# A change to a kernel

A Trainium2 kernel in raw Bass. Each change is traced through the code before it is run; then its result is given, and at the end why.

## The inputs

From the reference program:

~~~python
D_MODEL = 1024
BATCH = 1
SEQ = 2048
DEPTH = 1
DEC_BATCH = 1
DEC_SEQ = 32
PAST_LEN = 1024
CHUNK = 64
MIX_WIDTH = D_MODEL
D_POOL = MIX_WIDTH // 2
POOL_WINDOWS = (2, 4, 8, 16)
POOL_GROUPS = len(POOL_WINDOWS)
POOL_GC = D_POOL // POOL_GROUPS
POOL_HIST = max(POOL_WINDOWS) - 1
D_ATTN = MIX_WIDTH - D_POOL
HEAD_DIM = 64
N_HEADS = D_ATTN // HEAD_DIM
N_KV_HEADS = 2
KV_GROUP = N_HEADS // N_KV_HEADS
N_IDX_HEADS = 8
D_IDX = 32
TOPK_MAX = 256
Q_BLOCK = 128
NUM_BUCKETS = 32
MAX_DISTANCE = 1024
EPS = 1e-6
ATTN_SCALE = HEAD_DIM ** -0.5
INDEX_SCALE = (D_IDX ** -0.5) * (N_IDX_HEADS ** -0.5)
_IN_SIZES = (D_POOL, D_POOL, N_HEADS * HEAD_DIM, N_KV_HEADS * HEAD_DIM, N_KV_HEADS * HEAD_DIM,
             N_IDX_HEADS * D_IDX, D_IDX, N_IDX_HEADS, D_ATTN)
IN_COLS = sum(_IN_SIZES)
_SPLITS = tuple(int(s) for s in np.cumsum(_IN_SIZES)[:-1])
kernel_name = "hybrid_pool_dsa_streaming_step"
_drawn_inputs = setup_inputs
def setup_inputs(seed: int = 0) -> dict:
    key = jax.random.key(seed)
    ks = jax.random.split(key, 16)
    f32 = jnp.float32
    return {
        "x_prompt": jax.random.normal(ks[0], (BATCH, SEQ, D_MODEL), f32),
        "x_sample": jax.random.normal(ks[1], (DEC_BATCH, DEC_SEQ, D_MODEL), f32),
        "cache_k": jax.random.normal(ks[2], (DEPTH, DEC_BATCH, PAST_LEN, N_KV_HEADS, HEAD_DIM), f32),
        "cache_v": jax.random.normal(ks[3], (DEPTH, DEC_BATCH, PAST_LEN, N_KV_HEADS, HEAD_DIM), f32),
        "cache_kidx": jax.random.normal(ks[4], (DEPTH, DEC_BATCH, PAST_LEN, D_IDX), f32),
        "state_pool": jax.random.normal(ks[5], (DEPTH, DEC_BATCH, POOL_HIST, D_POOL), f32),
        "rel_bias": 0.5 * jax.random.normal(ks[6], (NUM_BUCKETS, N_HEADS), f32),
        "g_pre": 1.0 + 0.01 * jax.random.normal(ks[7], (DEPTH, D_MODEL), f32),
        "w_in": jax.random.normal(ks[8], (DEPTH, D_MODEL, IN_COLS), f32) * D_MODEL ** -0.5,
        "w_pool": jax.random.normal(ks[9], (DEPTH, POOL_GROUPS, POOL_GC, POOL_GC), f32) * POOL_GC ** -0.5,
        "pool_scale": 1.0 + 0.01 * jax.random.normal(ks[10], (DEPTH, D_POOL), f32),
        "w_out": jax.random.normal(ks[11], (DEPTH, MIX_WIDTH, D_MODEL), f32) * MIX_WIDTH ** -0.5,
        "g_post": 1.0 + 0.01 * jax.random.normal(ks[12], (DEPTH, D_MODEL), f32),
    }
def setup_inputs(seed=0):
    import zlib
    import numpy as np
    out = dict(_drawn_inputs(seed))
    spreads = {}
    factors = {}
    for name, (base, spread) in spreads.items():
        noise = np.random.default_rng([zlib.crc32(name.encode()), seed]).standard_normal(out[name].shape)
        drawn = base * np.exp(spread * noise) if base else spread * noise
        out[name] = __import__('jax').numpy.asarray(drawn.astype(out[name].dtype))
    for name, factor in factors.items():
        out[name] = (out[name] * factor).astype(out[name].dtype)
    return out
~~~

## The kernel

This version passes the check below. Parts that the changes do not touch are left out, as marked.

~~~python
from contextlib import ExitStack
import numpy as np
import concourse.bass as bass
from concourse import mybir
ALU = mybir.AluOpType
ACT = mybir.ActivationFunctionType
AX = mybir.AxisListType
F32 = mybir.dt.float32
F32R = mybir.dt.float32r
BF16 = mybir.dt.bfloat16
F16 = mybir.dt.float16
I32 = mybir.dt.int32
U32 = mybir.dt.uint32
P = 128
D = 1024
DC = D // P
SEQ, DEC, PAST = 2048, 32, 1024
CHUNK = 64
NPT = SEQ // P
ST = NPT
NT = NPT + 1
TOKENS = NT * P
DPOOL, NG = 512, 4
HIST = 15
UOFF = 16
NH, HD, NKV, GRP = 8, 64, 2, 4
NIH, DI = 8, 32
TOPK = 256
NBUCKETS = 32
EPS = 1e-6
ATTN_SCALE = HD ** -0.5
INDEX_SCALE = (DI ** -0.5) * (NIH ** -0.5)
C_U, C_GA, C_Q, C_K, C_V, C_QI, C_KI, C_WI, C_GB = 0, 512, 1024, 1536, 1664, 1792, 2048, 2080, 2088
COLS = 2600
BASE = {"GB": C_GB, "Q": C_Q, "GA": C_GA, "U": C_U}
FIRST_ORDER = [(kind, g) for g in range(4) for kind in ("GB", "Q", "GA", "U")]
LAST_ORDER = [(kind, g) for g in range(4) for kind in ("U", "GA")] + [(kind, g) for g in range(4) for kind in ("GB", "Q")]
GROUP = DC * P
TMW = C_GB - C_K
BIAS_TILES = 6
BIAS_W = BIAS_TILES * P
GLEN = BIAS_W + P - 1
MASKED = -1e30
KEPT = -1.0
UNSEEN = -2.0
LEAST = -3e38
ZOOM_AT = 16
ALL_ROUNDS = 26
EXPONENT = 0x7F800000
INVERSE = float(254 << 23)
MAGIC = float(0x5F3759DF)
EARLY = range(TOPK // P, 8)
SHARED = range(4, 8)
def search_pieces(t):
    first, n = (ZOOM_AT, 1) if t in SHARED else (0, 4)
    return [(r, min(r + n, ALL_ROUNDS)) for r in range(first, ALL_ROUNDS, n)]
BLOCKS = [(0, 4), (4, 4), (8, 4), (12, 2), (14, 3)]
SHARES = {4: [4, 4, 4, 4], 2: [8, 8], 3: [3, 3, 10]}
def key_tiles(t):
    return t + 1 if t < NPT else PAST // P + 1
def place_of(t):
    return t if t < NPT else PAST // P
def score_chunks(t):
    n = key_tiles(t) * P
    return [(a, min(a + 1024, n)) for a in range(0, n, 1024)]
def phase1_steps():
    steps = [("N", 0), ("WT",), ("N", 1)]
    unscaled = list(FIRST_ORDER)
    def scale(n):
        while unscaled and n:
            steps.append(("WG", *unscaled.pop(0)))
            n -= 1
    inside = {}
    pending = []
    found, sharing, closing, seeking, chosen = [], [], [], [], set()
    def spread(k):
        for _ in range(min(k, len(pending))):
            steps.append(pending.pop(0))
    def project(step, left, rounds=2):
        k = -(-len(pending) // left) if left > 0 else 0
        pieces = [pending.pop(0) for _ in range(min(k, len(pending), 2 * DC if step[0] == "TM" else DC))]
# ... lines 82 to 91 left out
    def seek():
        take_up()
        if seeking:
            steps.append(seeking.pop(0))
            if steps[-1][0] == "SM":
                chosen.add(steps[-1][1])
            take_up()
    def free(t):
        return t - 2 < EARLY[0] or t - 2 in chosen
    def take_up():
        while found and found[0] not in SHARED and free(found[0]):
            t = found.pop(0)
            steps.append(("SL", t))
            seeking.extend([("SP", t, *piece) for piece in search_pieces(t)] + [("SM", t)])
# ... lines 106 to 122 left out
    def pool_part():
        while windows:
            steps.append(("PD", *windows[0]))
            short.append(("PL", *windows.pop(0)))
    def transposes(t):
        short.extend(("TR", t, part) for part in range(3))
    def settle():
        while short:
            steps.append(short.pop(0))
    def scores(t):
        return [("I", t, h, c) for c in range(len(score_chunks(t))) for h in range(NIH)] if t >= TOPK // P else []
    for b, (t0, nt) in enumerate(BLOCKS):
        last = b == len(BLOCKS) - 1
# ... lines 136 to 217 left out
def build(nc, A):
    ctx = ExitStack()
    with ctx:
        keep = {}
        def sb(stack, name, shape, dt):
            return stack.enter_context(nc.sbuf_tensor(name, shape, dt))
        def sem(name):
            return ctx.enter_context(nc.semaphore(name))
        def dram(name, shape, dt=F32):
            return nc.dram_tensor(name, shape, dt, kind="Internal").ap()
# ... lines 228 to 238 left out
        loaded = {name: ctx.enter_context(nc.semaphore(name)) for name in ("eb_in", "v_in", "S_in0")}
# ... lines 240 to 243 left out
        loaded |= {name: ctx.enter_context(nc.semaphore(name)) for name in ("qh_in0", "qh_in1", "ql_in0")}
        unit = sb(ctx, "unit", [P, NT], F32)
        banks = [ctx.enter_context(nc.psum_tensor(f"bank{i}", [P, 512], F32)) for i in range(4)]
        wide = [ctx.enter_context(nc.psum_tensor(f"wide{i}", [P, 1024], F32)) for i in range(2)]
# ... lines 248 to 270 left out
    def __init__(self, sb, st, tiles, keys):
        self.above = sb(st, f"above{keys}", [P, keys], BF16)
        self.reach = sb(st, f"reach{keys}", [P, keys], BF16)
        self.cand, self.cnt, self.side, self.room, self.lo, self.hi = (
            sb(st, f"search{keys}_{i}", [P, tiles], F32) for i in range(6))
class Slot:
    def __init__(self, B, i):
        self.above, self.reach = B.above, B.reach
        self.cand, self.cnt, self.side, self.room, self.lo, self.hi = (
            x[:, i:i + 1] for x in (B.cand, B.cnt, B.side, B.room, B.lo, B.hi))
def half_width(r):
    return 2.0 ** -r
def normalise(dve, done, n, B, scores, units):
    for s, unit in zip(scores, units):
        dve.tensor_scalar(s, s, unit, None, ALU.mult).then_inc(done, 1)
    dve.memset(B.cand[:, 0:len(scores)], 0.0).then_inc(done, 1)
    return n + len(scores) + 1
def recentre(dve, done, n, B, scores):
    m = len(scores)
    dve.wait_ge(done, n)
    for i, s in enumerate(scores):
        dve.tensor_scalar(s, s, B.cand[:, i:i + 1], None, ALU.subtract).then_inc(done, 1)
    dve.wait_ge(done, n + m)
    dve.memset(B.cand[:, 0:m], 0.0).then_inc(done, 1)
    return n + m + 1
def halve(dve, done, n, B, scores, first, last):
    m = len(scores)
    for r in range(first, last):
# ... lines 299 to 314 left out
def choose(dve, done, n, B, i, s, parts=(0, 1, 2)):
    def link(ins):
        nonlocal n
        ins.then_inc(done, 1)
        n += 1
    half = half_width(ALL_ROUNDS - 1)
    col = slice(i, i + 1)
    w = s.shape[1]
    dve.wait_ge(done, n)
    if 0 in parts:
        link(dve.tensor_scalar(B.lo[:, col], B.cand[:, col], half, None, ALU.subtract))
        link(dve.tensor_scalar(B.hi[:, col], B.cand[:, col], half, None, ALU.add))
        dve.wait_ge(done, n)
        link(dve.tensor_scalar(B.above[:, 0:w], s, B.hi[:, col], None, ALU.is_gt, ALU.add, accum_out=B.cnt[:, col]))
        link(dve.tensor_scalar(B.reach[:, 0:w], s, B.lo[:, col], None, ALU.is_ge))
        dve.wait_ge(done, n)
        link(dve.tensor_scalar(B.room[:, col], B.cnt[:, col], -1.0, float(TOPK), ALU.mult, ALU.add))
# ... lines 332 to 340 left out
def homes(home):
    EB = home[:, 0:6 * GROUP].rearrange("p (h n) -> p h n", h=NH)
    S0 = home[:, 6 * GROUP:8 * GROUP]
    wout = home[:, 8 * GROUP:16 * GROUP].rearrange("p (c n) -> p c n", c=DC)
    vx = home[:, 16 * GROUP:16 * GROUP + NPT * 3 * HD].rearrange("p (j a d) -> p j a d", j=NPT, a=3)
    ma = home[:, 16 * GROUP + NPT * 3 * HD:16 * GROUP + NPT * 3 * HD + 2 * NG * P]\
        .rearrange("p (i g n) -> p i g n", i=2, g=NG)
    return EB, S0, wout, vx, ma
def load_q_tile(sp, out, part, t, came):
    both = part[:, t].rearrange("(k d) j n -> d k (j n)", k=NKV)
    for half in range(2):
        sp.dma_start(out[half * HD:(half + 1) * HD].rearrange("p k j n -> p k (j n)"), both).then_inc(came, 16)
def phase1(nc, A, sb, sem, identf, identb, k2, home, loaded, unit, xs, first_q, banks, wide, q_dram, gb_dram, ma_dram,
           s_dram, m_dram, g_dram, k_dram):
    steps, inside = phase1_steps()
    in_projection = {piece for pieces in inside.values() for piece in pieces}
    fa, fg, fd, fi = number(steps)
    norm_order = {s[1]: i for i, s in enumerate(x for x in steps if x[0] == "N")}
    pool_order = {s[1:]: i for i, s in enumerate(x for x in steps if x[0] == "PL")}
    with ExitStack() as st:
        WT = home[:, 16 * GROUP:16 * GROUP + DC * TMW].rearrange("p (c n) -> p c n", c=DC)
        WG = {part: home[:, i * GROUP:(i + 1) * GROUP].rearrange("p (c n) -> p c n", c=DC)
              for i, part in enumerate(LAST_ORDER)}
        EB, S0, wout, vx, ma = homes(home)
        rows_at = -(-nc.sbuf_base // 32) * 32
        sb(st, "rows_home", [P, 2 * DPOOL + 8], F32)
        rows = nc.alloc_sbuf_tensor_at("rows", [HIST, 2, DPOOL], F32, offset=rows_at)
        G = nc.alloc_sbuf_tensor_at("G", [NH, GLEN], F32, offset=rows_at)
# ... lines 369 to 386 left out
        S = sb(st, "S", [P, 2, 1024], F32)
# ... lines 388 to 391 left out
        U = sb(st, "U", [P, NG, UOFF + 512], F32)
        win = sb(st, "win", [P, 2, UOFF + 512], F32)
        B = Search(sb, st, 1, key_tiles(EARLY[-1]) * P)
# ... lines 395 to 442 left out
        g_stores = [s for s in steps if s[0] in ("GB", "PL")]
        g_slot = {s: i for i, s in enumerate(g_stores)}
        q_slot = {s: i for i, s in enumerate(x for x in steps if x[0] == "Q")}
        tm_order = {s[1]: i for i, s in enumerate(x for x in steps if x[0] == "TM")}
        scaled_at = {part: k + 1 for k, part in enumerate(FIRST_ORDER)}
        last_block = len(BLOCKS) - 1
        def width(b):
            return BLOCKS[b][1] * P if b < len(BLOCKS) - 1 else 2 * P + DEC
        def span(b):
            return width(b) if b < len(BLOCKS) - 1 else 2 * P + UOFF + DEC
        def place_in_block(t):
            return P * (t - max(t0 for t0, _ in BLOCKS if t0 <= t))
        def index_keys(t):
            return kiT if t < NPT else kiTs
        chunk_order = {(t, c): i for i, (t, c) in enumerate(
            (t, c) for t in range(TOPK // P, NT) for c in range(len(score_chunks(t))))}
        def chunks_to(t):
            return sum(len(score_chunks(u)) for u in range(TOPK // P, t + 1))
        def stores_of(i, n):
            return 16 * len(range(i, n, 2))
        def loads_of(t):
            return 16 * len(range(EARLY[0] + (t - EARLY[0]) % 2, t + 1, 2))
        def shared_by(t, r, part):
            return (1 + 3 * ZOOM_AT) * (t - SHARED[0]) + 1 + 3 * r + part
        with nc.Block() as block:
            @block.sync
            def _(sp):
                def load_x(i, t):
                    if i >= 3:
                        prev = [u for u in norm_order if norm_order[u] == i - 3][0]
                        sp.wait_ge(fa_full, fa["H", prev, 1] + 1)
                    if t == ST:
                        sp.wait_ge(x_zeroed, 1)
                        sp.dma_start(xs[0:DEC, i % 3, :], A["x_sample"][0]).then_inc(x_in[i % 3], 16)
                    else:
                        sp.dma_start(xs[:, i % 3, :], A["x_prompt"][0, t * P:(t + 1) * P, :]).then_inc(x_in[i % 3], 16)
                order = sorted(norm_order, key=norm_order.get)
                load_x(0, order[0])
                sp.dma_start(gpre[:], A["g_pre"]).then_inc(gpre_in, 16)
# ... lines 482 to 488 left out
                load_x(2, order[2])
                for k, part in enumerate(FIRST_ORDER):
                    if k == 2:
                        load_x(3, order[3])
# ... lines 493 to 506 left out
                def load_ck(j):
                    if j >= 2:
                        sp.wait_ge(ck_split, j - 1)
                    sp.dma_start(ck[:, j % 2, 0:NKV * HD], A["cache_k"][0, 0, j * P:(j + 1) * P].rearrange("t k d -> t (k d)"))\
                      .then_inc(ck_in[j % 2], 16)
                    sp.dma_start(ck[:, j % 2, NKV * HD:], A["cache_kidx"][0, 0, j * P:(j + 1) * P])\
                      .then_inc(ck_in[j % 2], 16)
                load_ck(0)
                load_ck(1)
                def store_keys(j):
                    sp.wait_ge(kst_full, j + 1)
                    sp.dma_start(k_dram[:, :, j * P:(j + 1) * P].rearrange("k p n -> p k n"), kst[:, j % 2])\
                      .then_inc(ks_out[j % 2], 16)
# ... lines 520 to 637 left out
            def _(pool):
# ... lines 639 to 649 left out
                for s in steps:
# ... lines 651 to 655 left out
                    elif s[0] == "PD":
                        b, g = s[1:]
                        w = 2 << g
                        T = span(b)
# ... lines 660 to 669 left out
                        step, level = 1, 0
                        while step < w:
                            a = UOFF - (w - 2 * step)
                            dst = win[:, level % 2, :]
# ... lines 674 to 687 left out
                        fin = src[:, UOFF:UOFF + T]
                        pool.tensor_scalar(fin, fin, 1.0 / w, None, ALU.mult).then_inc(win_chain, 1)
                        chain += 1
                        pool.wait_ge(win_chain, chain)
# ... lines 692 to 703 left out
            def _(act):
                def bias_row():
                    act.wait_ge(g_full, 1)
                    act.wait_ge(nfar_done, 1)
                    act.activation(G[:, 0:512], banks[2][0:NH, :], ACT.Exp, bias=nfar[:]).then_inc(g_exp, 1)
                    act.activation(G[:, 512:GLEN], banks[3][0:NH, 0:GLEN - 512], ACT.Exp, bias=nfar[:])\
                       .then_inc(g_exp, 1)
                def store_parts(j):
                    if j >= 2:
                        act.wait_ge(ks_out[j % 2], 16 * (j // 2))
                    return act.activation(kst[:, j % 2].rearrange("p k n -> p (k n)"), banks[3][:, 0:NKV * P], ACT.Copy)\
                              .then_inc(kst_full, 1)
                def turn(k):
                    if k - 1 in low_parts:
                        act.wait_ge(fa_free, k)
                low_parts = {fa[x] for x in steps if x[0] == "Q"}
                norms = rounds = 0
                for s in steps:
# ... lines 722 to 780 left out
                    elif s[0] == "TM":
                        t = s[1]
                        o = tm_order[t]
                        for part, (a, b) in enumerate(((0, 256), (256, 552))):
                            k = fa["TM", t, part]
                            turn(k)
# ... lines 787 to 801 left out
                    elif s[0] == "U":
# ... lines 803 to 808 left out
                        if b == len(BLOCKS) - 1:
                            act.activation(U[:, g, 2 * UOFF + 2 * P:2 * UOFF + 2 * P + DEC], banks[k % 2][:, 2 * P:T], ACT.Copy)
                            T = 2 * P
                        act.activation(U[:, g, UOFF:UOFF + T], banks[k % 2][:, 0:T], ACT.Copy).then_inc(fa_free, 1)
                    elif s[0] in ("GB", "GA"):
                        k = fg[s]
                        T = width(s[1])
# ... lines 816 to 870 left out
            def _(pe):
                def fa_bank(key):
                    k = fa[key]
                    if k >= 2:
                        pe.wait_ge(fa_free, k - 1)
                    return banks[k % 2]
                def fd_bank(key):
                    k = fd[key]
                    if k >= 1:
                        pe.wait_ge(fd_free, k)
                    else:
                        pe.wait_ge(g_exp, 2)
                    return banks[3]
                def contract(out, stationary, moving, pieces=(), by_row_block=None):
                    for c in range(DC):
                        if by_row_block is not None:
                            pe.wait_ge(by_row_block, c + 1)
                        mm = pe.matmul(out, stationary(c), moving(c), start=(c == 0), stop=(c == DC - 1))
                        if c < DC - 1:
                            for piece in pieces[c * len(pieces) // (DC - 1):(c + 1) * len(pieces) // (DC - 1)]:
                                if piece[0] == "I":
                                    score(*piece)
                                else:
                                    aside(*piece)
                    return mm
                def score(_, t, h, c):
                    k = fi["I", t, h, c]
                    a, b = score_chunks(t)[c]
                    if k >= 2:
                        pe.wait_ge(fi_free, k - 1)
                    pe.wait_ge(fd_free, fd["TR", t, 2] + 1)
                    for x in range(a, b, 512):
                        y = min(x + 512, b)
                        mm = pe.matmul(wide[k % 2][:, x - a:y - a], qiT[:, t % 2, h, :], index_keys(t)[:, x:y],
                                       start=True, stop=True)
                    mm.then_inc(fi_full, 1)
                def aside(*s):
# ... lines 908 to 930 left out
                    elif s[0] == "PL":
                        b, g = s[1:]
                        T = width(b)
# ... lines 934 to 937 left out
                        if b == len(BLOCKS) - 1:
                            pe.matmul(bank[:, 2 * P:T], wpool[:, g, :], fin[:, 2 * P + UOFF:2 * P + UOFF + DEC], start=True,
                                      stop=True)
                            T = 2 * P
# ... lines 942 to 947 left out
                for s in steps:
# ... lines 949 to 959 left out
                    elif s[0] == "TM":
                        t = s[1]
                        tt = place_in_block(t)
                        for part, (a, b) in enumerate(((C_K, C_QI), (C_QI, C_GB))):
                            bank = fa_bank(("TM", t, part))
                            pe.wait_ge(fa_free, last_h + 1)
                            pieces = inside[s][part * len(inside[s]) // 2:(part + 1) * len(inside[s]) // 2]
                            contract(bank[:, 0:b - a], lambda c: hT[:, c, tt:tt + P], lambda c: WT[:, c, a - C_K:b - C_K],
                                     pieces, wt_scaled if t == 0 and part == 0 else None).then_inc(fa_full, 1)
                    elif s[0] in ("Q", "GA", "U", "GB"):
                        b, g = s[1:]
                        T = width(b)
# ... lines 972 to 991 left out
                    elif s[0] == "NP":
                        bank = fd_bank(s)
                        last = UOFF + 2 * P + (UOFF + DEC) * s[1]
                        for g in range(NG):
                            pe.wait_ge(fa_free, fa["U", len(BLOCKS) - 1, g] + 1)
                            tr = pe.transpose(bank[0:HIST, g * P:(g + 1) * P], U[:, g, last - HIST:last], identf[:])
                        tr.then_inc(fd_full, 1)
                    elif s[0] in ("TR", "CK", "PL") and s not in in_projection:
# ... lines 1000 to 1003 left out
            def _(dve):
                n = 0
                splits = 0
                def split_high(parts, src):
                    dve.tensor_copy(parts[:, :, 0, :].bitcast(F32R), src).then_inc(dve_chain, 1)
                def split_low(parts, src):
                    return dve.tensor_tensor(parts[:, :, 1, :], src, parts[:, :, 0, :], ALU.subtract)
                for s in steps:
                    if s[0] == "N":
# ... lines 1013 to 1015 left out
                        n = inverse_root(dve, dve_chain, n, small[:, 0:1], small[:, 1:2], small[:, 2:3],
                                         ss[:, t:t + 1], 1.0 / D)
                        dve.tensor_scalar(xs[:, i % 3, :], xs[:, i % 3, :], small[:, 1:2], None, ALU.mult)\
                           .then_inc(h_ready, 1)
                    elif s[0] == "WT":
                        dve.wait_ge(g_full, 1)
                        dve.tensor_scalar(nfar[:], banks[3][0:NH, GLEN - 513:GLEN - 512], -1.0, None, ALU.mult)\
                           .then_inc(nfar_done, 1)
                        dve.wait_ge(gpre_in, 16)
                        for c in range(DC):
                            dve.wait_ge(wt_in[c], 16)
                            dve.tensor_scalar(WT[:, c, :], WT[:, c, :], gpre[:, c:c + 1], None, ALU.mult)\
                               .then_inc(wt_scaled, 1)
                    elif s[0] == "WG":
# ... lines 1030 to 1034 left out
                        if k == 12:
                            dve.wait_ge(small_in, 48)
                            dve.tensor_scalar(pscale[:], pscale[:], 0.5, None, ALU.mult).then_inc(pscale_set, 1)
                    elif s[0] == "TM":
                        t = s[1]
# ... lines 1040 to 1051 left out
                        if o >= 4:
                            dve.wait_ge(s_ready, chunks_to(t - 2))
                        dve.tensor_scalar(wi[:, o % 2, :], kq[:, o % 2, 544:552], INDEX_SCALE, None, ALU.mult)\
                           .then_inc(split_done, 1)
                        n += 3
# ... lines 1057 to 1085 left out
                    elif s[0] in ("GB", "GA"):
                        k = fg[s]
                        T = width(s[1])
# ... lines 1089 to 1102 left out
                    elif s[0] == "SP":
                        _, t, first, last = s
                        w = key_tiles(t) * P
                        row = Se[t % 2][:, 0:w]
                        if first == 0:
                            dve.wait_ge(Se_in[t % 2], loads_of(t))
                            n = normalise(dve, dve_chain, n, B, [row], [unit[:, t:t + 1]])
                        elif first == ZOOM_AT and t in SHARED:
                            dve.wait_ge(shared, shared_by(t, ZOOM_AT, 0))
                            dve.tensor_scalar(B.cand[:], minus[:, t % 2:t % 2 + 1], -1.0, None, ALU.mult)\
                               .then_inc(minus_taken, 1)
                            dve.wait_ge(minus_taken, t - SHARED[0] + 1)
                        n = halve(dve, dve_chain, n, B, [row], first, last)
                    elif s[0] == "SC":
                        _, t, part = s
# ... lines 1118 to 1128 left out
                    elif s[0] == "I":
# ... lines 1130 to 1138 left out
                        if h == 0:
                            dve.tensor_scalar(row, relu[:, k % 2, 0:b - a], w, None, ALU.mult).then_inc(relu_used, 1)
                            continue
                        dve.wait_ge(relu_used, k)
                        dve.scalar_tensor_tensor(row, relu[:, k % 2, 0:b - a], w, row, ALU.mult, ALU.add)\
                           .then_inc(relu_used, 1)
                        if h < NIH - 1:
                            continue
                        last = c == len(score_chunks(t)) - 1
                        dve.wait_ge(relu_used, k + 1)
                        dve.tensor_reduce(peak[:, c:c + 1], row, AX.X, ALU.max, apply_absolute_value=True).then_inc(dve_chain, 1)
                        n += 1
                        dve.wait_ge(dve_chain, n)
                        if not last:
                            dve.memset(small[:, 0:1], 0.0).then_inc(s_ready, 1)
                            continue
                        if c:
                            dve.tensor_tensor(peak[:, 0:1], peak[:, 0:1], peak[:, 1:2], ALU.max).then_inc(dve_chain, 1)
                            n += 1
                            dve.wait_ge(dve_chain, n)
                        dve.tensor_scalar(unit[:, t:t + 1], peak[:, 0:1], 1e-20, None, ALU.max).then_inc(dve_chain, 1)
                        dve.tensor_scalar(small[:, 3:4], peak[:, 0:1], 1e-20, UNSEEN, ALU.max, ALU.mult)\
                           .then_inc(dve_chain, 1)
                        n += 2
                        dve.wait_ge(dve_chain, n)
                        bits = unit[:, t:t + 1].bitcast(I32)
                        dve.tensor_scalar(bits, bits, EXPONENT, None, ALU.bitwise_and).then_inc(dve_chain, 1)
                        n += 1
                        dve.wait_ge(dve_chain, n)
# ... lines 1168 to 1172 left out
def phase2(nc, A, sb, sem, identf, identb, k2, home, loaded, unit, xs, first_q, banks, wide, q_dram, gb_dram, ma_dram,
           s_dram, m_dram, g_dram, k_dram):
    def chunks(t):
        n = key_tiles(t) * P
        return [(a, min(a + 512, n)) for a in range(0, n, 512)]
    def near(t, kt):
        return place_of(t) - kt < BIAS_TILES
    fx, fl, near_count = {}, {}, {}
    n_near = 0
    for t in range(NT):
        for h in range(NH):
            for c in range(len(chunks(t))):
                fx[t, h, c] = len(fx)
        fx[t, "X"] = len(fx)
        for kv in range(NKV):
            for kt in range(key_tiles(t)):
                fl[t, kv, kt] = len(fl)
                n_near += near(t, kt)
                near_count[t, kv, kt] = n_near
    def queries(t):
        return P if t < NPT else DEC
    def jobs(t):
        return [(t, kv, kt) for kv in range(NKV) for kt in range(key_tiles(t))] if 0 <= t < NT else []
    def last_fl(t, kv=NKV - 1):
        return fl[t, kv, key_tiles(t) - 1]
    def last_fx(t):
        return fx[t, NH - 1, len(chunks(t)) - 1]
    def sized(t):
        return [("X", t)] if 0 <= t < NT else []
    max_banks = [banks[0][:], banks[1][:], wide[1][:, 512:1024]]
    def maxima_of(t):
        return [(t, h, c) for h in range(NH) for c in range(len(chunks(t)))] if 0 <= t < NT else []
    NSK = PAST // P + 1
    FIRST = EARLY[-1] + 1
    HALVED = 1 + 3 * ZOOM_AT
    def searched(t):
        return FIRST <= t < NT
    def sslot(t):
        return (t - FIRST) % 3
    def spread(items, first, last):
        return [(first + (last - first) * i / max(len(items), 1), i, x) for i, x in enumerate(items)]
    def in_step(t, *series):
        placed = [(at - t, s, i, x) for s, items in enumerate(series) for at, i, x in items if t <= at < t + 1]
        return [x for *_, x in sorted(placed, key=lambda e: e[:3])]
    def in_order(*series):
        return in_step(0, *(spread(*x) for x in series))
    ACT_SPAN = {FIRST: (0.0, 1.6), FIRST + 1: (1.6, 3.3), FIRST + 2: (3.3, 5.0)}
    DVE_SPAN = {FIRST: (1.7, 3.2), FIRST + 1: (3.4, 4.6), FIRST + 2: (5.0, 5.85)}
    def act_rounds(u):
        pieces = [("N", u)]
        for r in range(ZOOM_AT):
            pieces += [("K", u, r), ("T", u, r)]
        return spread(pieces, *ACT_SPAN.get(u, (u - 4.8, u - 3.8)))
    def dve_rounds(u):
        return spread([("R", u, r) for r in range(ZOOM_AT, ALL_ROUNDS)], *DVE_SPAN.get(u, (u - 3.75, u - 2.15)))\
            + [(u - 2.1, 0, ("C", u)), (u - 1.95, 0, ("W", u))]
    def pe_step(t):
        before = t - 2 if 0 <= t - 2 < NT else None
        outs = [("O", before, i, c) for i in range(2) for c in range(DC)]
        outs = outs if before is not None else []
        return in_order(([("A", *j) for j in jobs(t)], 0.0, 1.0),
                        ([("M", *m) for m in maxima_of(t + 1)], 0.08, 0.78), (sized(t + 1), 0.82, 0.82),
                        (outs[:8], 0.04, 0.46), (outs[8:], 0.54, 0.98))
    def dve_step(t):
        series = [dve_rounds(u) for u in range(FIRST, NT)]
        series += [spread([("M", *m) for m in maxima_of(t + 1)], t + 0.08, t + 0.78)]
        if 0 <= t - 1 < NT:
            series.append([(t + 0.2, 0, ("I", t - 1))])
        if 0 <= t - 3 < NT:
            series.append([(t + 0.5, 0, ("P", t - 3))])
        if 0 <= t + 1 < NT:
            series.append([(t + 0.79, 0, ("L", t + 1)), (t + 0.86, 1, ("S", t + 1))])
        return in_step(t, *series)
    def act_step(t):
        series = [spread([("E", *j) for j in jobs(t)], t, t + 1)] + [act_rounds(u) for u in range(FIRST, NT)]
        if 0 <= t - 2 < NT:
            series.append([(t + 0.5, 0, ("Y", t - 2, 0)), (t + 0.999, 1, ("Y", t - 2, 1))])
        return in_step(t, *series)
    with ExitStack() as st:
        EB, S0, wout, vx, ma = homes(home)
        vxs = sb(st, "vxs", [P, NSK, 3, HD], F32)
        k2s = [sb(st, f"k2s{kv}", [P, NSK * P], F32R) for kv in range(NKV)]
        gpost = sb(st, "gpost", [P, D], F32)
        S1 = sb(st, "S2", [P, 2, SEQ], F32)
        S = [S0, S1[:, 0, :], S1[:, 1, :]]
        B = Search(sb, st, 3, SEQ)
        slots = [Slot(B, i) for i in range(3)]
        spare = sb(st, "spare", [P, 1], F32)
        mask = sb(st, "mask", [P, 3, SEQ], BF16)
        act_junk = sb(st, "act_junk", [P, SEQ], BF16)
        act_sum, act_side = (sb(st, f"act_search{i}", [P, 1], F32) for i in range(2))
        minus_cand = sb(st, "minus_cand", [P, 2], F32)
        enough = sb(st, "enough", [P, NT], F32)
        junk = sb(st, "max_junk", [P, 2, 512], BF16)
        qh = [first_q[0], first_q[1], sb(st, "qh2", [P, NKV, GRP, P], F32R)]
        ql = [first_q[2], sb(st, "ql1", [P, NKV, GRP, P], F32R)]
        gb = sb(st, "gb", [P, 2, 512], F32)
        xr = sb(st, "xr", [P, D], F32)
        E = sb(st, "E", [P, 4, GRP, P], F32)
        shift = sb(st, "shift", [P, 2, NH, P], BF16)
        osum = sb(st, "osum", [P, 2, 512], F32)
        den = sb(st, "den", [P, 2, 512], F32)
        yT = sb(st, "yT", [P, 2, 4, P], F32)
        sq = sb(st, "sq", [P, 512], BF16)
        mxp = sb(st, "mxp", [P, NH, 4], F32)
        nmax = sb(st, "nmax", [P, NH], F32)
        least = sb(st, "least", [P, 1], F32)
        base = sb(st, "base", [P, 2], F32)
        ss2 = sb(st, "ss2", [P, NT, 2], F32)
        root = sb(st, "root", [P, 4], F32)
        osb = sb(st, "osb", [P, 2, D], F32)
        eb_in, v_in = loaded["eb_in"], loaded["v_in"]
        wout_in = sem("wout_in")
        qh_in = [loaded["qh_in0"], loaded["qh_in1"], sem("qh_in2")]
        ql_in = [loaded["ql_in0"], sem("ql_in1")]
        gpost_in = sem("gpost_in")
        vx_set = sem("vx_set")
        S_in = [loaded["S_in0"], sem("S_in1"), sem("S_in2")]
        S_used = sem("S_used")
        mask_in = [sem(f"mask_in{i}") for i in range(3)]
# ... lines 1293 to 1312 left out
        with nc.Block() as block:
            @block.sync
            def _(sp):
                def load_S(t):
                    if not searched(t):
                        return
                    if t >= FIRST + 3:
                        sp.wait_ge(S_used, t - FIRST - 2)
                    n = key_tiles(t) * P
                    sp.dma_start(S[sslot(t)][:, 0:n], s_dram[t, :, 0:n]).then_inc(S_in[sslot(t)], 16)
                def load_mask(t):
                    if t in EARLY:
                        if t >= 3:
                            sp.wait_ge(fl_full, last_fl(t - 3) + 1)
                        n = key_tiles(t) * P
                        sp.dma_start(mask[:, t % 3, 0:n], m_dram[t, :, 0:n]).then_inc(mask_in[t % 3], 16)
                def load_high(t):
                    if t < NT:
                        if t >= 3:
                            sp.wait_ge(fl_full, last_fl(t - 3) + 1)
                        load_q_tile(sp, qh[t % 3][:].bitcast(F32), q_dram[0], t, qh_in[t % 3])
                def load_low(t):
                    if t < NT:
                        if t >= 2:
                            sp.wait_ge(fl_full, last_fl(t - 2) + 1)
                        load_q_tile(sp, ql[t % 2][:].bitcast(F32), q_dram[1], t, ql_in[t % 2])
                load_mask(2)
                load_high(2)
                def load_out_weights(i):
                    sp.dma_start(home[:, (8 + 4 * i) * GROUP:(12 + 4 * i) * GROUP],
                                 A["w_out"][:, 4 * i * GROUP:4 * (i + 1) * GROUP]).then_inc(wout_in, 16)
                for t in range(NT + 3):
# ... lines 1345 to 1359 left out
                    if t == 1:
                        load_S(FIRST + 1)
                        load_S(FIRST + 2)
                        load_out_weights(1)
                        sp.dma_start(gpost[:], A["g_post"].broadcast_to([P, D])).then_inc(gpost_in, 16)
                    if t + 5 >= FIRST + 3:
                        load_S(t + 5)
                    if t >= 3:
# ... lines 1368 to 1392 left out
            def _(pool):
                def mean(t):
                    pool.wait_ge(recip_done, t + 1)
                    n = queries(t)
                    means = osum[:, t % 2, 0:GRP * n]
                    pool.tensor_tensor(means, means, den[:, t % 2, 0:GRP * n], ALU.mult)\
                        .then_inc(mean_done, 1)
                    pool.wait_ge(gb_in[t % 2], 16 * (t // 2 + 1))
                    if t >= 2:
                        pool.wait_ge(o_full, 2 * (t - 1))
                    pool.wait_ge(mean_done, t + 1)
                    pool.tensor_tensor(yT[:, t % 2, :, 0:n], means.rearrange("p (j n) -> p j n", j=GRP),
                                       gb[:, t % 2].rearrange("p (j n) -> p j n", j=GRP)[:, :, 0:n], ALU.mult).then_inc(yT_done, 1)
                def residual(t):
                    r = P if t < NPT else DEC
                    pool.wait_ge(xr_in, 16 * (t + 1))
                    pool.wait_ge(post_done, t + 1)
                    pool.tensor_tensor(osb[0:r, t % 2, :], osb[0:r, t % 2, :], xr[0:r, :], ALU.add)\
                        .then_inc(res_done, 1)
# ... lines 1412 to 1416 left out
                pool.memset(vx[:, :, 1, :], 2.0).then_inc(vx_set, 1)
                for t in range(FIRST, NT):
                    pool.memset(enough[:, t:t + 1], key_tiles(t) * P - 2.0 * TOPK + 1.5).then_inc(enough_set, 1)
                pool.memset(vxs[:], 2.0).then_inc(vx_set, 1)
                pool.wait_ge(eb_in, 16)
                for t in range(NT + 3):
                    todo = jobs(t)
                    for i in range(len(todo) + 1):
                        if i == len(todo) // 3 and 0 <= t - 1 < NT:
# ... lines 1426 to 1439 left out
            def _(act):
                def take_sums(t, kv):
                    act.wait_ge(pv_step, last_fl(t, kv) + 1)
                    if t >= 2:
                        act.wait_ge(yT_done, t - 1)
                    own = slice(kv * HD, (kv + 1) * HD)
                    other = slice((1 - kv) * HD, (2 - kv) * HD)
                    n = GRP * queries(t)
                    act.activation(osum[own, t % 2, 0:n], wide[0][own, kv * 512:kv * 512 + n], ACT.Copy)\
                       .then_inc(sums_out, 1)
                    act.activation(den[own, t % 2, 0:n], wide[0][other, kv * 512:kv * 512 + n], ACT.Copy)\
                       .then_inc(sums_out, 1)
                load_q_tile(act, ql[1][:].bitcast(F32), q_dram[1], 1, ql_in[1])
                def halved_by(t, r, part):
                    return HALVED * (t - FIRST) + 1 + 3 * r + part
                act.wait_ge(enough_set, NT - FIRST)
                waiting = []
                for t in range(NT + 2):
                    for kind, *at in act_step(t):
                        if kind == "N":
                            u = at[0]
                            s = S[sslot(u)][:, 0:key_tiles(u) * P]
                            act.wait_ge(S_in[sslot(u)], 16 * ((u - FIRST) // 3 + 1))
                            act.activation(s, s, ACT.Copy, scale=unit[:, u:u + 1]).then_inc(halved, 1)
                        elif kind == "K":
# ... lines 1465 to 1474 left out
                        elif kind == "T":
                            u, r = at
                            if r == 0 and u >= FIRST + 2:
                                act.wait_ge(cand_taken, u - FIRST - 1)
                            act.wait_ge(halved, halved_by(u, r, 1))
                            act.activation(act_side[:], act_sum[:], ACT.Sign, bias=enough[:, u:u + 1])\
# ... lines 1481 to 1498 left out
                        else:
# ... lines 1500 to 1505 left out
                            act.activation(E[:, k % 4, :, 0:n],
                                           banks[2 + k % 2][:, 0:GRP * n].rearrange("p (j n) -> p j n", j=GRP), ACT.Exp,
                                           bias=base[:, t % 2:t % 2 + 1]).then_inc(fl_free, 1)
                            while waiting and last_fl(*waiting[0]) <= k - 2:
                                take_sums(*waiting.pop(0))
                            if kt == key_tiles(t) - 1:
                                waiting.append((t, kv))
                    if t == ST:
                        while waiting:
                            take_sums(*waiting.pop(0))
            @block.tensor
            def _(pe):
# ... lines 1518 to 1530 left out
                def spread_least(t):
                    k = fx[t, "X"]
                    pe.wait_ge(least_done, t + 1)
                    pe.wait_ge(fx_free, k - 2)
                    pe.matmul(max_banks[k % 3][:, 0:P], least[:].broadcast_to([P, P]), identf[:], start=True, stop=True)\
                      .then_inc(fx_full, 1)
# ... lines 1537 to 1581 left out
                for t in range(-1, NT + 2):
# ... lines 1583 to 1585 left out
                    for kind, *at in pe_step(t):
# ... lines 1587 to 1592 left out
                        else:
                            logits(*at)
                            behind.append(at)
                            if len(behind) > 2:
                                weighted_values(*behind.pop(0))
            @block.vector
            def _(dve):
                n = 0
                def link(ins):
                    nonlocal n
                    ins.then_inc(dk, 1)
                    n += 1
                def continue_search(u):
                    nonlocal n
                    dve.wait_ge(halved, HALVED * (u - FIRST + 1))
                    dve.tensor_scalar(slots[sslot(u)].cand, minus_cand[:, u % 2:u % 2 + 1], -1.0, None, ALU.mult)\
                       .then_inc(cand_taken, 1)
                    dve.wait_ge(cand_taken, u - FIRST + 1)
                def choose_keys(u):
                    nonlocal n
                    w = key_tiles(u) * P
                    if u > FIRST:
                        dve.wait_ge(mask_done, u - FIRST)
                    n = choose(dve, dk, n, slots[sslot(u)], 0, S[sslot(u)][:, 0:w])
                    dve.memset(spare[:], 0.0).then_inc(S_used, 1)
                def set_mask(u):
                    w = key_tiles(u) * P
                    dve.wait_ge(fl_full, last_fl(u - 3) + 1)
                    dve.tensor_scalar(mask[:, u % 3, 0:w], B.reach[:, 0:w], MASKED, KEPT, ALU.mult, ALU.add)\
                       .then_inc(mask_done, 1)
                def maximum(t, h, c):
                    if h == 0 and c == 0:
# ... lines 1625 to 1628 left out
                        else:
                            dve.wait_ge(mask_done, t - FIRST + 1)
                    k = fx[t, h, c]
                    a, b = chunks(t)[c]
# ... lines 1633 to 1637 left out
                def find_least(t):
                    dve.wait_ge(fx_free, last_fx(t) + 1)
                    if t >= 1:
                        dve.wait_ge(shift_done, t)
                    link(dve.tensor_reduce(nmax[:], mxp[:, :, 0:len(chunks(t))], AX.X, ALU.max, negate=True))
                    dve.wait_ge(dk, n)
                    dve.tensor_reduce(least[:], nmax[:], AX.X, ALU.max).then_inc(least_done, 1)
                def set_shift(t):
# ... lines 1646 to 1650 left out
                    dve.wait_ge(fx_free, fx[t, "X"] + 1)
                    link(dve.tensor_scalar(lift, lift, 0.0, None, ALU.max))
                    dve.wait_ge(dk, n)
                    link(dve.tensor_scalar(nmax[:], nmax[:], lift, KEPT, ALU.subtract, ALU.add))
# ... lines 1655 to 1657 left out
                def invert_sums(t):
                    dve.wait_ge(sums_out, 4 * (t + 1))
                    n = GRP * queries(t)
                    dve.reciprocal(den[:, t % 2, 0:n], den[:, t % 2, 0:n]).then_inc(recip_done, 1)
                def post_norm(t):
                    nonlocal n
                    dve.wait_ge(o_free, 4 * (t + 1))
                    link(dve.tensor_tensor(root[:, 3:4], ss2[:, t, 0:1], ss2[:, t, 1:2], ALU.add))
                    dve.wait_ge(dk, n)
                    n = inverse_root(dve, dk, n, root[:, 0:1], root[:, 1:2], root[:, 2:3], root[:, 3:4], 1.0 / D)
                    dve.wait_ge(gpost_in, 16)
                    dve.scalar_tensor_tensor(osb[:, t % 2], osb[:, t % 2], root[:, 1:2], gpost[:], ALU.mult, ALU.mult)\
                       .then_inc(post_done, 1)
                for t in range(-1, NT + 3):
                    for kind, *at in dve_step(t):
                        if kind == "R":
                            u, r = at
                            if r == ZOOM_AT:
                                continue_search(u)
                            n = halve(dve, dk, n, slots[sslot(u)], [S[sslot(u)][:, 0:key_tiles(u) * P]], r, r + 1)
# ... lines 1678 to 1691 left out
INPUTS = ["x_prompt", "x_sample", "cache_k", "cache_v", "cache_kidx", "state_pool", "rel_bias", "g_pre", "w_in",
          "w_pool", "pool_scale", "w_out", "g_post"]
OUTPUTS = {
# ... lines 1695 to 1700 left out
def tables():
# ... lines 1702 to 1708 left out
    assert bucket[-1] == half - 1 and n[-1] >= 558
    onehot = (bucket[None, :] == np.arange(NBUCKETS)[:, None]).astype(np.float32)
    fix = np.ones((P, NG, 16), np.float32)
    for g in range(NG):
# ... lines 1713 to 1720 left out
    def ordered(columns):
        return columns.reshape(1, D, NKV, GRP, HD).transpose(0, 1, 3, 2, 4).reshape(1, D, NH * HD)
    def by_partition(rows):
        return rows.reshape(DC, P, -1).transpose(1, 0, 2).reshape(P, -1)
# ... lines 1725 to 1732 left out
def program(nc, arrays):
    A = {n: nc.dram_tensor(n, a.shape, mybir.dt.from_np(a.dtype), kind="ExternalInput").ap() for n, a in arrays.items()}
    for n, shape in OUTPUTS.items():
        A[n] = nc.dram_tensor(n, shape, F32, kind="ExternalOutput").ap()
    build(nc, A)
def kernel(**inputs):
    import concourse.bacc as bacc
    from concourse.bass_utils import run_bass_kernel_spmd
    nc = bacc.Bacc("TRN2", target_bir_lowering=False, num_devices=1, dynamic_dma_scratch_size=1024)
    arrays = layout(inputs)
    program(nc, arrays)
    r = run_bass_kernel_spmd(nc, [arrays], core_ids=[0])
    return tuple(r.results[0][n] for n in OUTPUTS)
~~~

## The check

Each version is built for the chip and then run in the instruction-level simulator with its race detector on. The run must end, and the outputs must be finite and agree with the reference within bounds. A version can fail by a data race, a semaphore race, a deadlock, NaN or inf, wrong values, a read of memory that it has not written, or a refusal by the build. The simulator fills memory that was never written with NaN and refuses most reads of bytes that still belong to an earlier tile. The race detector takes semaphore waits and drains, with what follows from them, as order. Queue order serves between TensorE's matmuls and transposes, except in the row-tile case below; on another engine it does not order a compute instruction's write after an earlier compute instruction's read, whatever the distance. It also counts as data races, when nothing orders them, two engines on one PSUM bank and 32-partition quadrant, reads included; two matmuls from different row tiles of one tiling mode into one bank and quadrant; and two Pool instructions in which different Q7 cores both read or both write the same 16 partitions, the cores being counted from each operand's start partition. A wait on an engine's compute instruction covers its earlier compute instructions. Most reads of SBUF or PSUM bytes last written under another tensor's name are refused, padding included.

## Change 1, to the kernel above

~~~diff
--- before.py
+++ after.py
@@ -1216,16 +1216,35 @@
         return [x for *_, x in sorted(placed, key=lambda e: e[:3])]
     def in_order(*series):
         return in_step(0, *(spread(*x) for x in series))
-    ACT_SPAN = {FIRST: (0.0, 1.6), FIRST + 1: (1.6, 3.3), FIRST + 2: (3.3, 5.0)}
-    DVE_SPAN = {FIRST: (1.7, 3.2), FIRST + 1: (3.4, 4.6), FIRST + 2: (5.0, 5.85)}
-    def act_rounds(u):
+    def work(t):
+        return 2 * len(jobs(t)) + 0.4 * len(maxima_of(t + 1)) + 16
+    def evenly(items, first, last):
+        total = sum(work(t) for t in range(first, last))
+        placed = []
+        for i, x in enumerate(items):
+            t, left = first, total * i / len(items)
+            while left >= work(t):
+                left -= work(t)
+                t += 1
+            placed.append((t + left / work(t), i, x))
+        return placed
+    def act_pieces(u):
         pieces = [("N", u)]
         for r in range(ZOOM_AT):
             pieces += [("K", u, r), ("T", u, r)]
-        return spread(pieces, *ACT_SPAN.get(u, (u - 4.8, u - 3.8)))
-    def dve_rounds(u):
-        return spread([("R", u, r) for r in range(ZOOM_AT, ALL_ROUNDS)], *DVE_SPAN.get(u, (u - 3.75, u - 2.15)))\
-            + [(u - 2.1, 0, ("C", u)), (u - 1.95, 0, ("W", u))]
+        return pieces
+    def dve_pieces(u):
+        return [("R", u, r) for r in range(ZOOM_AT, ALL_ROUNDS)]
+    def act_rounds():
+        return evenly([x for u in range(FIRST, FIRST + 3) for x in act_pieces(u)], 0, FIRST - 2)\
+            + [x for u in range(FIRST + 3, NT) for x in spread(act_pieces(u), u - 4.8, u - 3.8)]
+    def dve_rounds():
+        n = ALL_ROUNDS - ZOOM_AT
+        wait = [None] * (n // 2 + 1)
+        early = evenly(wait + dve_pieces(FIRST) + wait[:1] + dve_pieces(FIRST + 1), 0, FIRST - 2)
+        return [x for x in early if x[2]] + spread(dve_pieces(FIRST + 2), FIRST - 1.95, FIRST - 0.2)\
+            + [x for u in range(FIRST + 3, NT) for x in spread(dve_pieces(u), u - 3.75, u - 2.15)]\
+            + [x for u in range(FIRST, NT) for x in ((u - 2.1, 0, ("C", u)), (u - 1.95, 0, ("W", u)))]
     def pe_step(t):
         before = t - 2 if 0 <= t - 2 < NT else None
         outs = [("O", before, i, c) for i in range(2) for c in range(DC)]
@@ -1234,7 +1253,7 @@
                         ([("M", *m) for m in maxima_of(t + 1)], 0.08, 0.78), (sized(t + 1), 0.82, 0.82),
                         (outs[:8], 0.04, 0.46), (outs[8:], 0.54, 0.98))
     def dve_step(t):
-        series = [dve_rounds(u) for u in range(FIRST, NT)]
+        series = [dve_rounds()]
         series += [spread([("M", *m) for m in maxima_of(t + 1)], t + 0.08, t + 0.78)]
         if 0 <= t - 1 < NT:
             series.append([(t + 0.2, 0, ("I", t - 1))])
@@ -1244,7 +1263,7 @@
             series.append([(t + 0.79, 0, ("L", t + 1)), (t + 0.86, 1, ("S", t + 1))])
         return in_step(t, *series)
     def act_step(t):
-        series = [spread([("E", *j) for j in jobs(t)], t, t + 1)] + [act_rounds(u) for u in range(FIRST, NT)]
+        series = [spread([("E", *j) for j in jobs(t)], t, t + 1)] + [act_rounds()]
         if 0 <= t - 2 < NT:
             series.append([(t + 0.5, 0, ("Y", t - 2, 0)), (t + 0.999, 1, ("Y", t - 2, 1))])
         return in_step(t, *series)
~~~

### Trace

1. The diff, hunk by hunk.
- Hunk 1 drops `ACT_SPAN` and `DVE_SPAN`, and adds `work`, `evenly`, `act_pieces`, `dve_pieces` and argument-less `act_rounds` and `dve_rounds`. It moves the rounds of tiles 8, 9, 10 on ScalarE and VectorE, touching `halved`, `cand_taken`, `minus_cand`, `B.above`, the search slots and `S`.
- Hunk 2 makes `dve_step` use one merged series.
- Hunk 3 does the same in `act_step`.
- No new buffer, bank, semaphore or instruction kind appears.

2. Constants. `EARLY = range(2, 8)`, so `FIRST = 8`. `ZOOM_AT = 16`, `ALL_ROUNDS = 26`, `HALVED = 1 + 3 * 16 = 49`. `evenly(..., 0, FIRST - 2)` covers steps 0 to 5. Each `act_pieces(u)` has 1 + 32 = 33 items, so ScalarE has 99. On VectorE `n = 10`, `wait` has 6 entries, and the list is 6 + 10 + 1 + 10 = 27 long.

3. `work(t) = 2 * len(jobs(t)) + 0.4 * len(maxima_of(t + 1)) + 16`.
- t=0: 2 jobs, 8 maxima: 23.2.
- t=1: 4 jobs, 8 maxima: 27.2.
- t=2: 6 jobs, 8 maxima: 31.2.
- t=3: 8 jobs, 16 maxima: 38.4.
- t=4: 10 jobs, 16 maxima: 42.4.
- t=5: 12 jobs, 16 maxima: 46.4.
The total is 208.8, with cumulative ends 23.2, 50.4, 81.6, 120, 162.4, 208.8. Since `i < len(items)`, the while loop never runs past t=5.

4. ScalarE positions.
- `("N", 8)` is index 0: 0.0.
- `("T", 8, 15)` is index 32: 67.49, step 2, 17.09/31.2 = 0.548, so 2.548.
- `("T", 9, 15)` is index 65: 137.09, so 4.403.
- `("T", 10, 0)` is index 68: 143.42, so 4.552.
- `("T", 10, 15)` is index 98: 206.69, so 5.954.

5. VectorE positions.
- `("R", 8, 16)` is index 6: 208.8 * 6/27 = 46.4, step 1, 23.2/27.2 = 0.853, so 1.853.
- `("R", 9, 16)` is index 17: 131.47, so 4.270.
- `("R", 9, 25)` is index 26: 201.07, so 5.833, before `("C", 8)` at 5.9.
- `("R", 10, r)` runs from 6.05 to 7.625, before `("C", 10)` at 7.9.

6. Can the first handoff be met? `continue_search(8)` runs at `("R", 8, 16)` and does `dve.wait_ge(halved, HALVED * (u - FIRST + 1))`, that is 49. `("N", 8)` gives 1. By `halved_by`, each round adds three, so round 15 supplies counts 47 to 49. Nothing less than all sixteen ScalarE rounds of tile 8 meets 49. VectorE stops at 1.853 for work that stands at 2.548 in ScalarE's order. The former spans had ScalarE end by 1.6 and VectorE begin at 1.7.

7. Is that merely a stall? What lies in ScalarE's order before 2.548 matters. `spread([("E", *j) for j in jobs(t)], t, t + 1)` gives six E items in step 2, at 2.0, 2.167, 2.333, 2.5, 2.667 and 2.833. Four precede `("T", 8, 15)`. Each exponentiates the logits of tile 2 from `banks[2 + k % 2]` with `bias=base[:, t % 2:t % 2 + 1]`. The Trainium skill's PSUM and TensorE pages give ScalarE a strict FIFO queue, so a later T cannot overtake a blocked E.

8. What do those E items need from VectorE? The shift of tile 2 comes from `("S", t + 1)` at `t + 0.86` in step 1, at 1.86. `in_step` sorts on `at - t`: 0.853 for `("R", 8, 16)`, 0.86 for `("S", 2)`. The R comes first, by 0.007, so VectorE reaches the 49 wait before `set_shift(2)`. `("L", 2)` at 1.79 is already past and does not produce the shift.

9. Could E(2) proceed without `set_shift(2)`? The printed part of `set_shift` finishes `lift` and `nmax`: `link(dve.tensor_scalar(nmax[:], nmax[:], lift, KEPT, ALU.subtract, ALU.add))`. These are the per-tile maxima that stabilise the exponent, and `shift` and `base` hold two tiles. The final write, with the waits in `logits` and at the head of the E branch, is left out. Yet the maximum-derived shift of tile 2 must precede its logits or its exponent, and the passing version needs a wait for it to be free of races. Those producers are VectorE's S items: `find_least(t)` also waits `shift_done` to t before reusing `nmax`.

10. The cycle follows: VectorE at `("R", 8, 16)` waits `halved >= 49`; ScalarE cannot issue `("T", 8, 15)` before E(2, ...); E(2, ...), directly or through TensorE's logits, waits for `set_shift(2)`; that stands behind the VectorE wait. How many of the tile 8 rounds lie before 2.0? Cumulative 50.4 corresponds to index 23.9, so items 0 to 23 are issued: N and 23 pieces, ending with K of round 11. Round 11's T and rounds 12 to 15 lie in step 2. The count cannot reach 49, whatever the engine speeds.

11. Does the same befall the second handoff? `("R", 9, 16)` at 4.270 wants 98, supplied by 4.403. Between them ScalarE needs E(4), whose shift S(4) is at 3.86, before 4.270. That is a stall without a cycle as far as the S dependency goes. The third has R at 6.05 and supply at 5.954, in order.

12. `minus_cand`: `("T", 10, 0)` waits `cand_taken >= 1`, given by `continue_search(8)` at 1.853, before 4.552 in order. Tiles 8 and 10 share column 0, and that wait protects it. Closed, were VectorE able to proceed.

13. Tie at 6.05: `("R", 10, 16)` and `("W", 8)` have equal keys, and the stable sort puts R first. Could it spoil `B.reach` between C(8) and W(8)? Body of `halve` is left out. In the former code R of tile u+1 (u-2.75 to u-1.15) also lay between C(u) at u-2.1 and W(u) at u-1.95 for u from 10 on, and that version gives right values, so those rounds do not overwrite `B.reach`. Tile 10 has its own slot 2. This tie adds no new kind of overlap.

14. Weighing. The one fault is the wait cycle of steps 6 to 10. It is fixed by instruction order, with rounds 12 to 15 of tile 8 behind E(2) and `set_shift(2)` behind their consumer. Among its unseen parts is the exact wait joining shift and logits. Nothing found earlier in the order gives a race or a bad value. The forecast is a deadlock in the second phase around step 2.

Verdict before the run: it deadlocks (chance of passing: 7 in 100).

### Result

The version deadlocked.

~~~text
DeadlockException: Deadlock detected!
simulate(): machine quiescent with 11 timeline(s) still parked — deadlock:
  Core 0: ACT waits for PE, PE waits for DVE, DVE waits for ACT.
  Core 0: ACT is stuck at I-8441 (EventSemaphore, just before kernel.py:1525): fl_full (Sem220) is 6 and must be >= 7. PE I-10485 (Matmult, kernel.py:1569) would add 1, but PE is stuck at it; 283 more instructions would add to it.
  Core 0: PE is stuck at I-10485 (Matmult, kernel.py:1569): shift_done (Sem219) is 2 and must be >= 3. DVE I-13481 (TensorScalarPtr, kernel.py:1675) would add 1, but comes 11 instructions after I-13461, where DVE is stuck; 14 more instructions would add to it.
  Core 0: DVE is stuck at I-13461 (TensorScalarPtr, kernel.py:1627): halved (Sem212) is 35 and must be >= 49. ACT I-8444 (Activation, kernel.py:1499) would add 1, but comes 2 instructions after I-8441, where ACT is stuck; 405 more instructions would add to it.
  Core 0: PL is stuck at I-7861 (TensorTensor, kernel.py:1455): fl_free (Sem221) is 6 and must be >= 7. ACT I-8442 (Acti
~~~

## Trying a fix

Steps 6 to 10 found it: VectorE wants `halved` 49 and sees 35 (N, eleven rounds, one K); TensorE's `shift_done` is 2, ScalarE's `fl_full` 6. The too short `wait` must put `("R", 8, 16)` past 2.548; lengthening it also moves step 11's 4.270 past 4.403.

~~~diff
--- before.py
+++ after.py
@@ -1241,5 +1241,5 @@
     def dve_rounds():
         n = ALL_ROUNDS - ZOOM_AT
-        wait = [None] * (n // 2 + 1)
+        wait = [None] * (n + 1)
         early = evenly(wait + dve_pieces(FIRST) + wait[:1] + dve_pieces(FIRST + 1), 0, FIRST - 2)
         return [x for x in early if x[2]] + spread(dve_pieces(FIRST + 2), FIRST - 1.95, FIRST - 0.2)\
~~~

With eleven fillers the list has 32 items. `("R", 8, 16)` falls at 71.775 of 208.8, position 2.685, after ScalarE's 2.548; `("R", 9, 16)` at 143.55, position 4.555, after 4.403. Ten fillers would give 67.35, just short of 67.49. `("R", 9, 25)` at 5.859 still precedes `("C", 8)` at 5.9, and `cand_taken` still reaches 1 before `("T", 10, 0)`. Left-out waits are the remaining risk, a small one. Chance of passing: 88 in 100.

The patched version passed the check.

The run confirms that the longer list clears the deadlock; it was not run on a chip. The patch cures the fault by moving the first handoff behind its supply; the second moves with it, and no wait is added. That `("R", 8, 16)` must pass 2.548 was stricter than the rule: a wait placed ahead of its last increment only stalls, unless the supplier first needs something that stands behind the wait. Ten fillers were not run. It gives up only the early place of VectorE's rounds for tiles 8 and 9; the even placing stays. Whether the second handoff had to move was not tested alone.

## Why change 1 failed

The deciding rule comes from code and message: each engine stops at an unmet wait in its own stream. A wait is safe only if nothing that its supplier needs first stands behind it. Before the change `ACT_SPAN` ended tile 8 at 1.6 and `DVE_SPAN` began at 1.7. The Trainium skill's TensorE page gives ScalarE and VectorE strict FIFO queues, and its hang page names unsatisfiable waits, so a chip would hang too (not run).

The trace in hindsight. The forecast was right, and steps 6 to 10 decided it. Step 9 rested on left-out lines for the link from shift to logits; the message settles it as TensorE waiting on `shift_done`. Step 11 tested only the S dependency of the second handoff and left the maxima chain untested; no run shows that handoff at 4.270. Step 13 is false in its premise: in the earlier version no round of tile u+1 ran between C(u) and W(u). Round 20 stood at u-2.11, before C(u) at u-2.1, and round 21 tied with W(u) at u-1.95, where the lower series index put W(u) first. The overlap was therefore new, and with `halve` left out the earlier version could not show `B.reach` safe. The patched version keeps the tie at 6.05, and `("R", 10, 21)` at 6.925 between C(9) and W(9), and passes, so the overlap is no fault under the checker.

To carry over. When a change re-places pieces of work in several engines' instruction orders, compare the position of each cross-engine wait with the last increment it needs. Then check whether the supplier, before that increment, needs anything that stands behind the wait.
